# A change to a kernel

A Trainium2 kernel in raw Bass. Each change is traced through the code before it is run; then its result is given, and at the end why.

## The inputs

From the reference program:

~~~python
D_MODEL = 1024
BATCH = 1
SEQ = 512
DEPTH = 2
HEAD_DIM = 64
N_HEADS = D_MODEL // HEAD_DIM
SB_HEADS = N_HEADS // 2
NSA_HEADS = N_HEADS - SB_HEADS
NSA_KV_GROUPS = 2
FOX_HEADS = N_HEADS
CMP_LEN = 32
CMP_STRIDE = 16
SEL_LEN = 64
SEL_TOP = 16
WINDOW = 512
N_BRANCH = 3
Q_BLOCK = 128
ROPE_THETA = 500000.0
ROT_DIM = HEAD_DIM // 4
D_FF = 256 * ((8 * D_MODEL // 3 + 255) // 256)
CONV_WIDTH = 3
NORM_EPS = 1e-6
N_EVEN = (DEPTH + 1) // 2
N_ODD = DEPTH // 2
SB_W = SB_HEADS * HEAD_DIM
NSA_QW = NSA_HEADS * HEAD_DIM
NSA_KVW = NSA_KV_GROUPS * HEAD_DIM
EVEN_SPLITS = (SB_W, SB_W, SB_W, NSA_QW) + (NSA_KVW,) * 6 + (NSA_HEADS * N_BRANCH,)
EVEN_IN = sum(EVEN_SPLITS)
FOX_W = FOX_HEADS * HEAD_DIM
ODD_SPLITS = (FOX_W, FOX_W, FOX_W, FOX_HEADS)
ODD_IN = sum(ODD_SPLITS)
DEPTH_2 = 1
CTX_LEN = 256
GRID_W = 64
NA_HEADS = 8
NA_WIDTH = NA_HEADS * HEAD_DIM
NA_WIN_ROWS = 8
NA_WIN_COLS = 16
GM_GROUPS = 8
GM_CHUNK = 128
GM_WIDTH = D_MODEL // 2
PEER_HEADS = 8
EPS = 1e-6
def setup_inputs(seed=0):
    out = dict(first_inputs(seed))
    for name, value in second_inputs(seed + 1).items():
        if name != "x":
            out[name + "_2"] = value
    return out
def setup_inputs(seed=0):
    import zlib
    import numpy as np
    out = dict(_drawn_inputs(seed))
    spreads = {}
    factors = {'attn_norm': 2.957,
     'ev_cmp_pos_k': 8.0,
     'ffn_conv_b': 3.838,
     'final_norm': 2.691,
     'ctx_2': 6.579,
     'c_ctx_2': 4.355,
     'ada_b_2': 3.747,
     'norm1_g_2': 8.0,
     'norm2_g_2': 192.842,
     'na_rpb_2': 200.0,
     'gm_ln_g_2': 64.0,
     'gm_bs_2': 34.594,
     'w_proj_a_2': 2.861,
     'final_g_2': 178.181}
    for name, (base, spread) in spreads.items():
        noise = np.random.default_rng([zlib.crc32(name.encode()), seed]).standard_normal(out[name].shape)
        drawn = base * np.exp(spread * noise) if base else spread * noise
        out[name] = jnp.asarray(drawn.astype(out[name].dtype))
    for name, factor in factors.items():
        out[name] = (out[name] * factor).astype(out[name].dtype)
    return out
~~~

## The kernel

This version passes the check below. Parts that the changes do not touch are left out, as marked.

~~~python
import itertools
from contextlib import ExitStack
import numpy as np
import concourse.bass as bass
from concourse import mybir
F32 = mybir.dt.float32
F32R = mybir.dt.float32r
U32 = mybir.dt.uint32
ALU = mybir.AluOpType
ACT = mybir.ActivationFunctionType
AX = mybir.AxisListType
P = 128
D = 1024
KT = D // P
# ... lines 15 to 28 left out
HK = 128
# ... lines 30 to 36 left out
G_TOK = 32
TD = T - P
G_BATCH = TD // G_TOK
PEER_GROUPS = 16
AHEAD = 6
FILLS = {n: a for a, n in enumerate((0, 2, 3, 5, 6, 8))}
SCALE = 0.125
# ... lines 44 to 67 left out
    def next(self, *event):
        self.n += self.step
        if event:
            self.marks[event] = self.n
        return self.sem, self.step
    def mark(self, *event):
        self.marks[event] = self.n
    def here(self):
        return self.sem, self.n
    def at(self, *event):
        return self.sem, self.known[event] if self.known else 1
class Bank:
    def __init__(self, table, signals):
        self.known, self.signals, self.marks = table.get("taken", {}), signals, {}
    def taken(self, u, signal):
        self.marks[u] = (signal.name, signal.n)
    def at(self, u):
        name, n = self.known.get(u, ("act_done", 1))
        return self.signals[name].sem, n
def program(nc, io, table):
    top = ExitStack()
    te, ve, sc, gp, sy = nc.tensor, nc.vector, nc.scalar, nc.gpsimd, nc.sync
# ... lines 90 to 95 left out
    w_hi_made, w_lo_made, w_used = signal("weights_hi"), signal("weights_lo"), signal("weights_used")
    bank_of = Bank(table, signals)
    def sb(stack, name, shape, dt=F32):
        return stack.enter_context(nc.sbuf_tensor(name, shape, dt))
    bank = [top.enter_context(nc.psum_tensor(f"bank{b}", [P, 512], F32)) for b in range(8)]
    lin = bank[0:2]
# ... lines 102 to 140 left out
    def fetch_weights(U):
        for u in U:
            src, s = units[u], raw_slot[u]
            if raw_before[u] is not None:
                sy.wait_ge(*w_lo_made.at(raw_before[u]))
            sy.dma_start(w_raw[s][:, 0:width(u)], io[src][fetched[src]]).then_inc(*w_in[s].next(u))
            fetched[src] += 1
    def take(n, fetch=True):
        a = taken_units[0]
        taken_units[0] += n
        U = list(range(a, a + n))
        if fetch:
            fetch_weights(U)
        return U
    def width(u):
        return FFH * P if units[u] == "w11" else D
    def split_hi(u):
        if u < n_units:
            s, n = u % 2, width(u)
            sc.wait_ge(*w_in[raw_slot[u]].at(u))
            if u >= 2:
                sc.wait_ge(*w_used.at(u - 2))
            sc.activation(w_hi[s][:, 0:n], w_raw[raw_slot[u]][:, 0:n], ACT.Copy).then_inc(*w_hi_made.next(u))
    def split_lo(u):
        if u < n_units:
            s, n = u % 2, width(u)
            ve.wait_ge(*w_hi_made.at(u))
            ve.tensor_tensor(w_lo[s][:, 0:n], w_raw[raw_slot[u]][:, 0:n], w_hi[s][:, 0:n], ALU.subtract).then_inc(*w_lo_made.next(u))
# ... lines 169 to 173 left out
    def unit(u, groups, ready=None):
        s = u % 2
        te.wait_ge(*w_hi_made.at(u))
        if u >= 2:
            te.wait_ge(*bank_of.at(u - 2))
        step = 0
        for low in (False, True):
            if low:
                te.wait_ge(*w_lo_made.at(u))
            for out, blocks in groups:
                for k, (w, hi, lo) in enumerate(blocks):
# ... lines 185 to 187 left out
                    for wt, moving in (((wl, hi),) if low else ((wh, hi), (wh, lo))):
                        m = te.matmul(out, wt, moving, start=(not low and k == 0 and moving is hi), stop=(low and k == len(blocks) - 1))
                        step += 1
                        if low and out is groups[-1][0] and k == len(blocks) - 1:
                            m.then_inc(*w_used.next(u))
                        if step % 3 == 0:
                            yield
    def run(steps, n=1 << 30):
        for _ in range(n):
            if next(steps, "ended") == "ended":
                break
# ... lines 199 to 209 left out
    def loaded(name):
        return signal(name, 16)
# ... lines 212 to 261 left out
    def rstd_scalar(name):
# ... lines 263 to 265 left out
        sc.activation(ny[:, :], t_bank[1][:, :], ACT.Copy).then_inc(*act.next(name, "rstd"))
# ... lines 267 to 350 left out
    def twin_norm(name, ctx_name, before, squares, cx, hc_hi, hc_lo):
# ... lines 352 to 379 left out
        def scalar():
# ... lines 381 to 385 left out
            sc.activation(ny[:, :], s_bank[1][:, :], ACT.Copy).then_inc(*act.next("final", "rstd"))
# ... lines 387 to 425 left out
    def out_scalar(name, U, then=None, gain=None):
# ... lines 427 to 433 left out
    def out_vector(name, U, then=None, gain=None, by=None, beside=None):
        for n, u in enumerate(U):
# ... lines 436 to 438 left out
            ve.wait_ge(*w_used.at(u))
            if by is None:
                ve.tensor_tensor(x[:, n, :], lin[u % 2][:, :], x[:, n, :], ALU.add).then_inc(*dve.next(name, "x", n))
            else:
                ve.scalar_tensor_tensor(x[:, n, :], lin[u % 2][:, :], by(n), x[:, n, :], ALU.mult, ALU.add).then_inc(*dve.next(name, "x", n))
# ... lines 444 to 446 left out
    def out_proj(name, before, hi, lo, then, gain=None, by=None):
        U = take(KT)
# ... lines 449 to 487 left out
    def nsa(norm_name, st, o_hi, o_lo):
        names = ("gates", "k_cmp", "v_cmp", "k_sel", "k_win", "v_sel", "v_win")
        U, UQ = dict(zip(names, take(7))), take(4)
# ... lines 491 to 590 left out
        def first_vector():
            def take_made(name):
                u = U[name]
                ve.wait_ge(*w_used.at(u))
                n = 24 if name == "gates" else P
                scaled(made[name][:, :], lin[u % 2][0:n, :], n).then_inc(*dve.next("made", name))
# ... lines 597 to 639 left out
            ve.wait_ge(*w_used.at(UQ[0]))
# ... lines 641 to 644 left out
        slots = 4 * TT * 3
# ... lines 646 to 700 left out
        def scalar():
            after(sc, "nsa projections")
            for g in range(slots + 3):
                m, b, p, i, w = place(g)
                if 2 <= g < slots + 2:
                    m2, b2, p2, i2, w2 = place(g - 2)
                    for hh in range(2):
# ... lines 708 to 711 left out
                        sc.activation(PT[hh][b2][0:n, 0:(w2 + P - 1) // P, :], t_bank[hh][0:n, 0:max(w2, P)].rearrange("p (j q) -> p j q", q=P),
                                      ACT.Copy).then_inc(*act.next("nsa moved", hh, g - 2))
# ... lines 714 to 721 left out
                if g >= 3 and (g - 3) % 12 == 11:
                    p2 = (g - 3) // 12
                    sc.wait_ge(*pe.at("nsa sums", 1, g - 3))
                    sc.activation(o_hi[:, 4 + p2, :], o_banks[p2 % 2][:, :], ACT.Copy).then_inc(*act.next("nsa out", p2))
        def vector():
            ve.wait_ge(*pool.at("masks"))
            for g in range(slots + 3):
# ... lines 729 to 751 left out
                if g < slots:
                    if p < 3 and g % 12 == 2:
                        split_lo(UQ[p + 1] + 1)
                    if p < 3 and g % 12 == 9:
                        ve.wait_ge(*w_used.at(UQ[p + 1]))
# ... lines 757 to 781 left out
    def pair_scalar(U, buffers, s, name, p):
# ... lines 783 to 789 left out
        turned(v[s][:, :, :], lin[U[2] % 2], TT).then_inc(*act.next(name, "ready", p))
        bank_of.taken(U[2], act)
    def pair_tensor(U, buffers, name, p):
# ... lines 793 to 796 left out
        turn(vT, lin[U[2] % 2], TT).then_inc(*pe.next(name, "v turned", p))
        yield
    def pair_vector(U, buffers, s, name, p, gain=None, flip=False):
        q, k, v, vT = buffers
        for n, dst in enumerate((q[s], k[s], vT)):
# ... lines 802 to 804 left out
            ve.wait_ge(*w_used.at(U[n]))
            to = dst[:, ::-1] if flip and n else dst[:, :]
            if n == 0 and gain is not None:
                ve.scalar_tensor_tensor(dst[:, :], lin[U[n] % 2][:, :], gain, ny[:, :], ALU.mult, ALU.mult).then_inc(*dve.next(name, "q", p))
            else:
                scaled(to, lin[U[n] % 2][:, :]).then_inc(*dve.next(name, "qkv"[n], p))
# ... lines 811 to 813 left out
    def stick(before, st, o_hi, o_lo):
        U = [take(3) for _ in range(4)]
# ... lines 816 to 828 left out
        def tensor():
            after(te, before)
            run(pair_tensor(U[0], buffers, "sb", 0))
            for m in range(steps + 2):
# ... lines 833 to 835 left out
                if i == 0:
                    more = pair_tensor(U[p + 1], buffers, "sb", p + 1) if p < 3 else iter(())
# ... lines 838 to 867 left out
        def scalar():
# ... lines 869 to 872 left out
            for m in range(steps + 2):
# ... lines 874 to 876 left out
                if i == 0:
                    more = pair_scalar(U[p + 1], buffers, (p + 1) % 2, "sb", p + 1) if p < 3 else iter(())
# ... lines 879 to 889 left out
                if m >= 2:
                    for hh in range(2):
                        sc.wait_ge(*pe.at("sb turned", hh, m - 2))
                        sc.activation(PT[hh][m % 2][:, 0:i2 + 1, :], t_bank[hh][:, 0:(i2 + 1) * P].rearrange("p (j q) -> p j q", q=P),
                                      ACT.Copy).then_inc(*act.next("sb moved", hh, m - 2))
# ... lines 895 to 906 left out
                if m >= 2 and i2 == TT - 1:
                    sc.wait_ge(*pe.at("sb sums", 1, m - 2))
                    sc.activation(o_hi[:, p2, :], o_banks[p2 % 2][:, :], ACT.Copy).then_inc(*act.next("sb out", p2))
        def vector():
# ... lines 911 to 915 left out
            for m in range(steps + 2):
# ... lines 917 to 919 left out
                if i == 0:
                    more = pair_vector(U[p + 1], buffers, (p + 1) % 2, "sb", p + 1, flip=True) if p < 3 else iter(())
# ... lines 922 to 952 left out
    def modulation(layer, before, st):
        RING = 4
# ... lines 955 to 995 left out
    def ffn(layer, norm_name, before, st, then, gain=None):
# ... lines 997 to 1015 left out
        def scalar():
            for half, (U, V) in enumerate(halves):
                for f in range(FFH):
# ... lines 1019 to 1033 left out
                    sc.activation(g_hi[:, f, :], gf[:, :], ACT.Copy).then_inc(*act.next(name, "g hi", half, f))
# ... lines 1035 to 1047 left out
        def vector():
            products = products_vector()
            for half, (U, V) in enumerate(halves):
                for f in range(FFH):
# ... lines 1052 to 1062 left out
                    ve.wait_ge(*w_used.at(ua))
                    ve.wait_ge(*dve.here())
                    scaled(a_in[:, 2:T + 2], lin[ua % 2][:, :]).then_inc(*dve.next(name, "a", half, f))
# ... lines 1066 to 1076 left out
                    ve.wait_ge(*w_used.at(ub))
                    scaled(bn[:, :], lin[ub % 2][:, :]).then_inc(*dve.next(name, "b", half, f))
# ... lines 1079 to 1109 left out
    def fox(norm_name, before, st, o_hi, o_lo):
        uf = take(1)[0]
        U = [take(3) for _ in range(8)]
# ... lines 1113 to 1131 left out
        def tensor():
# ... lines 1133 to 1136 left out
            turn(vT, lin[U[0][2] % 2], TT).then_inc(*pe.next("fx", "v turned", 0))
            for m in range(steps + 1):
                p, i = divmod(m, TT)
                kw = (i + 1) * P
                if i == 0:
                    more = pair_tensor(U[p + 1], buffers, "fx", p + 1) if p < 7 else iter(())
# ... lines 1143 to 1174 left out
        def scalar():
# ... lines 1176 to 1190 left out
            turned(v[0][:, :, :], lin[U[0][2] % 2], TT).then_inc(*act.next("fx", "ready", 0))
            bank_of.taken(U[0][2], act)
            for m in range(steps + 1):
                p, i = divmod(m, TT)
                kw = (i + 1) * P
                if i == 0:
                    more = pair_scalar(U[p + 1], buffers, (p + 1) % 2, "fx", p + 1) if p < 7 else iter(())
                if m:
                    p2, i2 = divmod(m - 1, TT)
                    for hh in range(2):
                        sc.wait_ge(*pe.at("fx turned", hh, m - 1))
                        sc.activation(PT[hh][(m - 1) % 2][:, 0:i2 + 1, :], t_bank[hh][:, 0:(i2 + 1) * P].rearrange("p (j q) -> p j q", q=P),
                                      ACT.Copy).then_inc(*act.next("fx moved", hh, m - 1))
# ... lines 1204 to 1211 left out
                if m and i == 0:
                    sc.wait_ge(*pe.at("fx sums", 1, m - 1))
                    sc.activation(o_hi[:, p2, :], o_banks[p2 % 2][:, :], ACT.Copy).then_inc(*act.next("fx out", p2))
        def vector():
# ... lines 1216 to 1220 left out
            ve.wait_ge(*w_used.at(uf))
            scaled(z[:, :], lin[uf % 2][:, :]).then_inc(*dve.next("fx f"))
            bank_of.taken(uf, dve)
            ve.wait_ge(*w_used.at(U[0][0]))
            ve.scalar_tensor_tensor(q[0][:, :], lin[U[0][0] % 2][:, :], -SCALE, ny[:, :], ALU.mult, ALU.mult).then_inc(*dve.next("fx", "q", 0))
# ... lines 1226 to 1237 left out
            ve.wait_ge(*w_used.at(U[0][1]))
            scaled(k[0][:, :], lin[U[0][1] % 2][:, :]).then_inc(*dve.next("fx", "k", 0))
            bank_of.taken(U[0][1], dve)
            split_lo(U[0][2] + 1)
            ve.wait_ge(*w_used.at(U[0][2]))
            scaled(vT[:, :], lin[U[0][2] % 2][:, :]).then_inc(*dve.next("fx", "v", 0))
# ... lines 1244 to 1246 left out
            for m in range(steps + 1):
                p, i = divmod(m, TT)
                kw = (i + 1) * P
                if i == 0:
                    more = pair_vector(U[p + 1], buffers, (p + 1) % 2, "fx", p + 1, -SCALE) if p < 7 else iter(())
# ... lines 1252 to 1286 left out
    def neighbour(norm_name, before, st, y_hi, y_lo, hc_hi, hc_lo):
        U = [take(3) for _ in range(4)]
# ... lines 1289 to 1308 left out
        def pair_tensor_ctx(p):
# ... lines 1310 to 1322 left out
            turn(vT, lin[U[p][2] % 2], TT).then_inc(*pe.next("na v turned", p))
# ... lines 1324 to 1326 left out
        def pair_scalar_ctx(p):
# ... lines 1328 to 1331 left out
            for n, dst in enumerate((q[s][:, :], k[s][:, local], vT[:, local])):
# ... lines 1333 to 1337 left out
                sc.wait_ge(*w_used.at(u))
                sc.activation(dst.rearrange("p (c r) -> p c r", c=DH), by_column(lin[u % 2][:, :]), ACT.Copy,
                              scale=1.0 if n else -SCALE).then_inc(*act.next("na", "qkv"[n], p))
                if n:
                    sc.activation((k[s] if n == 1 else vT)[:, NA_CTX:], x_bank[:, (n - 1) * CTX:n * CTX], ACT.Copy).then_inc(*act.next("na ctx", n, p))
# ... lines 1343 to 1346 left out
            turned(v[s][:, 0:TT, :], lin[U[p][2] % 2], TT).then_inc(*act.next())
# ... lines 1348 to 1356 left out
        def tensor():
            run(pair_tensor_ctx(0))
            for m in range(steps + 1):
                p, i = divmod(m, TT)
                if i == 0:
                    more = pair_tensor_ctx(p + 1) if p < 3 else iter(())
# ... lines 1363 to 1391 left out
        def scalar():
# ... lines 1393 to 1396 left out
            for m in range(steps + 1):
                p, i = divmod(m, TT)
                if i == 0:
                    more = pair_scalar_ctx(p + 1) if p < 3 else iter(())
# ... lines 1401 to 1415 left out
                if m and i == 0:
                    p2 = p - 1
                    sc.wait_ge(*pe.at("na sums", 1, m - 1))
                    sc.activation(y_hi[:, p2, :].rearrange("p (r c) -> p r c", c=DH), by_row(o_bank[:, :]), ACT.Copy).then_inc(*act.next("na out", p2))
        def vector():
            after(ve, before)
            run(pair_vector_ctx(0))
            for m in range(steps + 1):
                p, i = divmod(m, TT)
                if i == 0:
                    more = pair_vector_ctx(p + 1) if p < 3 else iter(())
# ... lines 1427 to 1469 left out
    def gating(before, st, y_hi, y_lo):
        V, U = take(CT), take(CT)
# ... lines 1472 to 1512 left out
        def scalar():
# ... lines 1514 to 1517 left out
            for k, u in enumerate(V):
                split_hi(u + 1)
                sc.wait_ge(*w_used.at(u))
                sc.activation(gv[:, k, :], lin[u % 2][:, :], ACT.Gelu_apprx_tanh).then_inc(*act.next("gv", k))
                bank_of.taken(u, act)
            def gelu_u(k):
                u = U[k]
                split_hi(u + 1)
                sc.wait_ge(*w_used.at(u))
                sc.activation(gu[:, k, :], lin[u % 2][:, :], ACT.Gelu_apprx_tanh).then_inc(*act.next("gu", k))
# ... lines 1528 to 1536 left out
            sc.wait_ge(*w_used.at(U[2]))
            sc.activation(gu[:, 2, :], lin[U[2] % 2][:, :], ACT.Gelu_apprx_tanh).then_inc(*act.next("gu", 2))
# ... lines 1539 to 1542 left out
            for n in range(TT):
                sc.wait_ge(*pe.at("gv turned", n))
                sc.activation(vn[:, n, :], t_bank[n % 2][:, :], ACT.Copy).then_inc(*act.next("vn", n))
            for k in range(CT):
                sc.wait_ge(*dve.at("gm mixed", k))
                sc.activation(y_hi[:, k, :], mix[k % 2][:, :], ACT.Copy).then_inc(*act.next("gm hi", k))
        def vector():
# ... lines 1550 to 1558 left out
            split_lo(U[1] + 1)
            split_lo(U[2] + 1)
# ... lines 1561 to 1566 left out
            split_lo(U[3] + 1)
# ... lines 1568 to 1582 left out
    def merge(before, st, a_hi, a_lo, b_hi, b_lo, m_hi, m_lo):
        U = [take(3) for _ in range(KT)]
# ... lines 1585 to 1587 left out
        def tensor():
            after(te, before)
            for n, (ua, ub, uc) in enumerate(U):
# ... lines 1591 to 1594 left out
                run(unit(uc, [(lin[uc % 2][:, :], [(k, a_hi[:, k, :], a_lo[:, k, :]) for k in range(CT)]),
                              (x_bank[:, :], [(CT + k, b_hi[:, k, :], b_lo[:, k, :]) for k in range(CT)])]))
        def scalar():
            after(sc, before)
            sc.preload_act_table_set("sigmoid_and_others")
            for n, (ua, ub, uc) in enumerate(U):
                for name, u, dst in (("ga", ua, ga), ("gb", ub, gb)):
                    split_hi(u + 1)
                    sc.wait_ge(*w_used.at(u))
                    if n:
                        sc.wait_ge(*dve.at("merged", n - 1))
                    sc.activation(dst[:, :], lin[u % 2][:, :], ACT.Sigmoid).then_inc(*act.next(name, n))
                    bank_of.taken(u, act)
                split_hi(uc + 1)
                sc.wait_ge(*dve.at("merged", n))
                sc.activation(m_hi[:, n, :], mm[:, :], ACT.Copy).then_inc(*act.next("m hi", n))
        def vector():
            after(ve, before)
            for n, (ua, ub, uc) in enumerate(U):
                for u in (ua, ub, uc):
                    split_lo(u + 1)
                ve.wait_ge(*w_used.at(uc))
                ve.wait_ge(*act.at("gb", n))
                ve.tensor_tensor(ga[:, :], lin[uc % 2][:, :], ga[:, :], ALU.mult).then_inc(*dve.next("merge a", n))
                bank_of.taken(uc, dve)
# ... lines 1620 to 1628 left out
    u_dram = nc.dram_tensor("hidden_ahead", (AHEAD * H8, P, TD), F32).ap()
    g_dram = nc.dram_tensor("expert_weights", (G_BATCH, P, HK, G_TOK), F32).ap()
    u_out = [signal(f"u_out{b}", 16) for b in range(2)]
    g_out = [signal(f"g_out{b}", 16) for b in range(2)]
    dense = slice(P, T)
    hd_blocks = [(k, h_hi[:, k, dense], h_lo[:, k, dense]) for k in range(KT)]
    def hd_unit(u):
        return unit(u, [(lin[u % 2][:, 0:TD], hd_blocks)])
    def ahead_scalar(U, stage, first):
        for n, u in enumerate(U, first):
            b = n % 2
            split_hi(u + 1)
            yield
            sc.wait_ge(*w_used.at(u))
            if n >= 2:
                sc.wait_ge(*u_out[b].at(n - 2))
            sc.activation(stage[b][:, :], lin[u % 2][:, 0:TD], ACT.Copy).then_inc(*act.next("ahead", n))
            bank_of.taken(u, act)
            sc.wait_ge(*act.here())
            sc.dma_start(u_dram[n], stage[b][:, :]).then_inc(*u_out[b].next(n))
# ... lines 1649 to 1662 left out
    def keys(before, st, vals, index, work):
        U = take(16)
# ... lines 1665 to 1667 left out
        keys_in = loaded("keys_in")
# ... lines 1669 to 1681 left out
        def scalar():
            after(sc, before)
            sc.dma_start(keysT[:, :, :], io["keys"]).then_inc(*keys_in.next("in"))
            for j in range(17):
                if j < 16:
                    u = U[j]
                    split_hi(u + 1)
                    sc.wait_ge(*w_used.at(u))
                    if j >= 2:
                        sc.wait_ge(*pe.at("key scores", j - 2))
                    sc.activation(qT[j % 2][:, :], lin[u % 2][:, :], ACT.Copy).then_inc(*act.next("query", j))
                    bank_of.taken(u, act)
                if j:
# ... lines 1695 to 1698 left out
                    sc.activation(ps[b][:, :, :], t_bank[b][:, :].rearrange("p (n k) -> p n k", n=TT), ACT.Copy).then_inc(*act.next("key scores", j - 1))
# ... lines 1700 to 1719 left out
    def combine(before, st, vals, index, work, stage, gT, iT, jT, less_g, less_i, own_h, own_g, own_e, first_rows):
        U = take(32)
# ... lines 1722 to 1736 left out
        slot16_in = loaded("slot16_in")
        def turn_res(i):
            te.wait_ge(*dve.at("slots", i))
            if i >= 2:
                te.wait_ge(*act.at("slots", i - 1))
            for n in range(3):
                m = te.transpose(t_bank[0][:, n * P:(n + 1) * P], res[i % 2][:, n, :], ident[:, :])
            m.then_inc(*pe.next("slots", i))
        def tensor():
            after(te, before)
            for n, u in enumerate(U):
                run(hd_unit(u))
# ... lines 1749 to 1757 left out
        def take_res(i):
            sc.wait_ge(*pe.at("slots", i))
            for n, dst, scale in ((0, gT, 1.0), (1, iT, 1.0), (2, jT, 1.0), (0, less_g, -1.0), (1, less_i, -1.0)):
                sc.activation(dst[:, (i - 1) * P:i * P], t_bank[0][:, n * P:(n + 1) * P], ACT.Copy, scale=scale).then_inc(*act.next("slots", i))
        def scalar():
# ... lines 1763 to 1765 left out
            more = ahead_scalar(U, stage, 0)
# ... lines 1767 to 1769 left out
            run(more, 14)
            sc.wait_ge(*pe.at("whole h"))
            for half in range(2):
                sc.activation(own_h[:, half * KT // 2:(half + 1) * KT // 2, :], o_banks[half][:, :].rearrange("p (k c) -> p k c", c=P), ACT.Copy).then_inc(*act.next("own h"))
            exp(0)
            run(more, 16)
            exp(1)
            run(more, 16)
            exp(2)
            run(more)
# ... lines 1780 to 1783 left out
        def vector():
# ... lines 1785 to 1787 left out
            def finish(i):
# ... lines 1789 to 1797 left out
                ve.tensor_reduce(r[:, 2, :], o3[1], AX.X, ALU.add).then_inc(*dve.next("slots", i))
                ve.wait_ge(*dve.here())
                if i == 0:
                    ve.scalar_tensor_tensor(own_f[:, :], r[:, 1, :], float(P), r[:, 2, :], ALU.mult, ALU.add).then_inc(*dve.next())
                    ve.wait_ge(*dve.here())
                    ve.tensor_copy(own_e[:, :], own_f[:, :]).then_inc(*dve.next("own e"))
                    ve.tensor_copy(own_g[:, :], r[:, 0, :]).then_inc(*dve.next("own g"))
                    ve.wait_ge(*dve.here())
            o3 = [o[:, :, :, :].rearrange("p h k a -> p (h k) a") for o in oh]
            for i in range(TT):
# ... lines 1808 to 1825 left out
                for n, (at, by) in enumerate(((32, -8.0), (48, -4.0), (64, -3.0))):
# ... lines 1827 to 1841 left out
                if i == 3:
                    ve.wait_ge(*pe.at("slots", 1))
# ... lines 1844 to 1862 left out
                        o = oh[1][:, heads, :, :]
                        gp.wait_ge(*dve.at("places", 1, i))
                        gp.tensor_tensor(o, o, idxf[:, heads, 1, :].unsqueeze(2).to_broadcast([P, 4, K16, K16]), ALU.mult).then_inc(*pool.next("picked", i))
        tensor()
        scalar()
        vector()
# ... lines 1869 to 1875 stand in the diff
        B = [sb(st, f"oneB{b}", [P, 4, P]) for b in range(HOLD)]
        G = [sb(st, f"G{b}", [P, HK, G_TOK]) for b in range(2)]
        away = [sb(st, f"away{b}", [P, P]) for b in range(2)]
        iota_in = loaded("iota_in")
        banks = s_bank + t_bank
        groups = TD // 4
# ... lines 1882 to 1889 stand in the diff
                if s >= 4:
                    te.wait_ge(*act.at("G", s - 4))
# ... lines 1892 to 1898 stand in the diff
            more = ahead_scalar(U, stage, 32)
            sc.wait_ge(*iota_in.at("in"))
            def last_one(s):
                if s < groups:
                    t = 4 * s + 3
                    if s >= HOLD:
# ... lines 1905 to 1907 left out
                    sc.activation(away[s % 2][:, :], iota[:, :], ACT.Abs, bias=less_i[:, t:t + 1]).then_inc(*act.next())
                    sc.wait_ge(*act.here())
                    sc.activation(A[s % HOLD][:, 3, :], away[s % 2][:, :], ACT.Relu, scale=less_g[:, t:t + 1],
                                  bias=gT[:, t:t + 1]).then_inc(*act.next("last one A", s))
            for s in range(3):
                last_one(s)
# ... lines 1914 to 1920 stand in the diff
                last_one(s + 3)
                sc.wait_ge(*pe.at("G", s))
                sc.activation(G[half][:, :, grp * 4:grp * 4 + 4], banks[s % 4][:, :].rearrange("p (t i) -> p i t", t=4),
                              ACT.Copy).then_inc(*act.next("G", s))
                if grp == G_TOK // 4 - 1:
                    sc.wait_ge(*act.here())
                    sc.dma_start(g_dram[batch], G[half][:, :, :]).then_inc(*g_out[half].next(batch))
            run(more)
        def vector():
            after(ve, before)
            ve.wait_ge(*iota_in.at("in"))
            for s in range(groups):
                if s >= HOLD:
                    ve.wait_ge(*pe.at("G", s - HOLD))
                for n in range(3):
                    t = 4 * s + n
                    ve.tensor_scalar(A[s % HOLD][:, n, :], iota[:, :], iT[:, t:t + 1], gT[:, t:t + 1], ALU.is_equal, ALU.mult).then_inc(*dve.next("one A", s))
                if s % 2 == 0:
                    ve.tensor_tensor(B[s % HOLD][:, :, :], iota[:, :].unsqueeze(1).to_broadcast([P, 4, P]),
# ... lines 1940 to 1947 stand in the diff
            gp.wait_ge(*iota_in.at("in"))
            for s in range(1, groups, 2):
                if s >= HOLD:
                    gp.wait_ge(*pe.at("G", s - HOLD))
                for n in range(4):
                    t = 4 * s + n
                    gp.tensor_scalar(B[s % HOLD][:, n, :], iota[:, :], jT[:, t:t + 1], None, ALU.is_equal).then_inc(*pool.next("one B", s))
        tensor()
        scalar()
# ... lines 1957 to 1962 stand in the diff
        n = 0
        for c in range(SLOTS // CHUNK + 1):
            for kind, chunk in (("u", c), ("v", c - 1)):
                if 0 <= chunk < SLOTS // CHUNK:
                    for slot in range(chunk * CHUNK, (chunk + 1) * CHUNK):
                        yield n, kind, slot
                        n += 1
    def fetch_row(ring, own_e, n, kind, slot):
        if n >= RING:
            gp.wait_ge(*dve.at("own row", n - RING))
        gp.indirect_dma_start(ring[n % RING][:, :], None, io["u_rows" if kind == "u" else "v_rows"],
                              bass.IndirectOffsetOnAxis(ap=own_e[:, slot:slot + 1], axis=0)).then_inc(*rows_in[n % RING].next(n))
    def first_rows(ring, own_e):
# ... lines 1976 to 1982 stand in the diff
            if n in FILLS:
                ahead.append(take(KT, False))
        Gin = sb(st, "Gin", [P, G_BATCH, H8, G_TOK])
        af = [hf[j][:, 0:TD] for j in range(2)]
        e_parts = [[sb(st, f"e_{n}{b}", [P, KT, TD], F32R) for n in ("hi", "lo")] for b in range(2)]
        quarters = [sb(st, f"ahead{s}", [P, 2, TD]) for s in range(2)]
        own_a = sb(st, "own_a", [P, SLOTS])
        own_w = sb(st, "own_w", [P, SLOTS])
        own_y = sums[:, :].rearrange("p (k c) -> p k c", c=P)
        g_in = [loaded(f"G_in{half}") for half in range(2)]
        quarter_in = [loaded(f"ahead_in{s}") for s in range(2)]
        fetches = 2 * SLOTS
        room, start = [], 5
        for n in range(len(whole)):
# ... lines 1997 to 2001 left out
        def fetch_g(g, half, last):
            if last is not None:
                sy.wait_ge(*dve.at("weighted", last, KT // 2 * half + KT // 2 - 1))
            i = slice(KT // 2 * half, KT // 2 * (half + 1))
            sy.dma_start(Gin[:, :, i, :].rearrange("p b i t -> p b (i t)"),
                         g_dram[:, :, g * H8 + i.start:g * H8 + i.stop, :].rearrange("b p i t -> p b (i t)")).then_inc(*g_in[half].next(g))
        def fetch_ahead(a, q):
            if a < AHEAD:
                if q >= 2:
                    sy.wait_ge(*act.at("gelu", a, 2 * q - 3))
                elif a:
                    sy.wait_ge(*act.at("gelu", a - 1, 2 * q + 5))
                at = a * KT + 2 * q
                sy.dma_start(quarters[q % 2][:, :, :], u_dram[at:at + 2, :, :].rearrange("u p t -> p u t")).then_inc(*quarter_in[q % 2].next(a, q))
        def out_units(V, g, hi, lo):
            blocks = [(k, hi[:, k, :], lo[:, k, :]) for k in range(KT)]
            for n, u in enumerate(V):
                run(unit(u, [(lin[u % 2][:, 0:TD], blocks)], (lambda k: dve.at("e", g, k)) if n == 0 else None))
                if g == PEER_GROUPS - 1 and n == 0:
                    te.wait_ge(*dve.at("own row", fetches - 1))
                    for k in range(KT):
                        m = te.transpose(s_bank[k // 4][:, k % 4 * P:(k % 4 + 1) * P], own_y[:, k, :], ident[:, :])
# ... lines 2024 to 2029 stand in the diff
                out_units(V, g, *e_parts[0])
                if n in FILLS:
                    out_units(ahead[FILLS[n]], FILLS[n], *e_parts[1])
        order = []
        def gelu(g, j, src):
# ... lines 2035 to 2038 left out
        def hidden_hi(g, j, hi):
            sc.wait_ge(*dve.at("weighted", g, j))
            sc.activation(hi[:, j, :], af[j % 2], ACT.Copy).then_inc(*act.next("e hi", g, j))
        def hidden_lo(g, j, hi, lo, own, n):
# ... lines 2043 to 2047 left out
            run(own, n)
            ve.wait_ge(*act.at("e hi", g, j))
            ve.tensor_tensor(lo[:, j, :], f, hi[:, j, :], ALU.subtract).then_inc(*dve.next("e", g, j))
        def fill_scalar(a, j):
            if j == 0 and a:
                sc.wait_ge(*w_used.at(ahead[a - 1][KT - 1]))
            if j % 2 == 0:
                sc.wait_ge(*quarter_in[j // 2 % 2].at(a, j // 2))
            gelu(a, j, quarters[j // 2 % 2][:, j % 2, :])
            hidden_hi(a, j, e_parts[1][0])
        def own_scalar():
            for n, kind, slot in own_rows():
                if kind == "u" and slot % CHUNK == CHUNK - 1:
                    now = slice(slot + 1 - CHUNK, slot + 1)
                    sc.wait_ge(*dve.at("own row", n))
                    sc.activation(own_w[:, now], own_a[:, now], ACT.Gelu_apprx_tanh).then_inc(*act.next("own gelu", slot))
                yield
        def own_vector():
            for n, kind, slot in own_rows():
                row = ring[n % RING][:, :].rearrange("p (k c) -> p k c", c=P)
                if kind == "v" and slot % CHUNK == 0:
                    now = slice(slot, slot + CHUNK)
                    ve.wait_ge(*act.at("own gelu", slot + CHUNK - 1))
                    ve.tensor_tensor(own_w[:, now], own_w[:, now], own_g[:, now], ALU.mult).then_inc(*dve.next())
                    ve.wait_ge(*dve.here())
                ve.wait_ge(*rows_in[n % RING].at(n))
                if kind == "u":
                    ve.scalar_tensor_tensor(row, row, 1.0, own_h[:, :, :], ALU.mult, ALU.mult,
                                            accum_out=own_a[:, slot:slot + 1]).then_inc(*dve.next("own row", n))
                elif slot == 0:
                    ve.tensor_scalar(own_y, row, own_w[:, 0:1], None, ALU.mult).then_inc(*dve.next("own row", n))
                else:
                    ve.wait_ge(*dve.at("own sum", slot - 1))
                    ve.scalar_tensor_tensor(own_y, row, own_w[:, slot:slot + 1], own_y, ALU.mult, ALU.add).then_inc(*dve.next("own row", n))
                if kind == "v":
                    dve.mark("own sum", slot)
                yield
# ... lines 2085 to 2090 stand in the diff
            def own_rows_done():
                run(own, used_by(done - 1) - used_by(done - 2))
            for i, (g, U, V) in enumerate(whole):
                for j, u in enumerate(U):
                    split_hi(u + 1)
                    sc.wait_ge(*w_used.at(u))
                    gelu(g, j, lin[u % 2][:, 0:TD])
                    bank_of.taken(u, act)
# ... lines 2099 to 2101 left out
                for n, u in enumerate(V):
                    split_hi(u + 1)
# ... lines 2104 to 2112 left out
                if i in FILLS:
                    for u in ahead[FILLS[i]]:
                        split_hi(u + 1)
                        own_rows_done()
                        done += 1
        def add_out(n, u, g):
            ve.wait_ge(*w_used.at(u))
            ve.scalar_tensor_tensor(x[:, n, dense], lin[u % 2][:, 0:TD], mod[:, 5 * KT + n, 0:1], x[:, n, dense], ALU.mult, ALU.add).then_inc(*dve.next("peer", "x", g, n))
            bank_of.taken(u, dve)
        def add_own():
            ve.wait_ge(*pe.at("own y"))
            for n in range(KT):
                ve.scalar_tensor_tensor(x[:, n, 0:P], s_bank[n // 4][:, n % 4 * P:(n % 4 + 1) * P], mod[:, 5 * KT + n, 0:1], x[:, n, 0:P],
# ... lines 2126 to 2131 stand in the diff
                for j, u in enumerate(U):
                    split_lo(u + 1)
                    if i == 0 and j == 0:
                        run(own, start)
                    hidden_lo(g, j, *e_parts[0], own, used_by(done) - used_by(done - 1))
                    done += 1
                for n, u in enumerate(V):
                    split_lo(u + 1)
                    if i in FILLS:
                        hidden_lo(FILLS[i], n, *e_parts[1], own, used_by(done) - used_by(done - 1))
                    else:
                        run(own, used_by(done) - used_by(done - 1))
# ... lines 2144 to 2148 left out
                if i in FILLS:
                    for n, u in enumerate(ahead[FILLS[i]]):
                        split_lo(u + 1)
                        run(own, used_by(done) - used_by(done - 1))
                        done += 1
                        add_out(n, u, FILLS[i])
        def sync():
# ... lines 2156 to 2166 stand in the diff
                if i:
                    fetch_weights(U)
                fetch_weights(V[:2])
                if i in FILLS:
                    a = FILLS[i]
                    fetch_g(a, 0, g)
# ... lines 2173 to 2177 left out
                    fetch_weights(ahead[a][:1])
                    fetch_g(g + 1, 0, a)
                    fetch_weights(ahead[a][1:2])
                    fetch_ahead(a + 1, 0)
                    fetch_weights(ahead[a][2:4])
                    fetch_ahead(a + 1, 1)
                    fetch_g(g + 1, 1, a)
                    fetch_weights(ahead[a][4:])
# ... lines 2186 to 2192 left out
        def gpsimd():
            rows = itertools.islice(own_rows(), RING, None)
            for n, kind, slot in rows:
                fetch_row(ring, own_e, n, kind, slot)
            after(gp, before)
            gp.wait_ge(*pe.at("own y"))
# ... lines 2199 to 2219 left out
    with ExitStack() as st:
        o_hi = sb(st, "o_hi", [P, KT, T], F32R)
        o_lo = sb(st, "o_lo", [P, KT, T], F32R)
        with ExitStack() as s2:
            nsa("attn0", s2, o_hi, o_lo)
        with ExitStack() as s2:
            stick("nsa", s2, o_hi, o_lo)
# ... lines 2227 to 2229 left out
    with ExitStack() as st:
        o_hi = sb(st, "fo_hi", [P, KT, T], F32R)
        o_lo = sb(st, "fo_lo", [P, KT, T], F32R)
        with ExitStack() as s2:
            fox("attn1", "ffn0", s2, o_hi, o_lo)
        out_proj("od_out", "fox", o_hi, o_lo, "ffn_norm1", ffn_gain[1])
    with ExitStack() as st:
        cx = sb(st, "ctx_x", [P, KT, CTX])
        cx_in = loaded("ctx_in")
# ... lines 2239 to 2242 left out
        with ExitStack() as s2:
            ffn(1, "ffn_norm1", "od_out", s2, "final")
        ya = [sb(st, f"ya{p}", [P, CT, T], F32R) for p in range(2)]
        with ExitStack() as s2:
            hc_hi = sb(s2, "hc_hi", [P, KT, CTX], F32R)
            hc_lo = sb(s2, "hc_lo", [P, KT, CTX], F32R)
            twin_norm("norm1", "ctx", "ffn1", "final", cx, hc_hi, hc_lo)
            neighbour("norm1", "ctx", s2, *ya, hc_hi, hc_lo)
        yb = [sb(st, f"yb{p}", [P, CT, T], F32R) for p in range(2)]
        with ExitStack() as s2:
            gating("neighbour", s2, *yb)
        with ExitStack() as s2:
            m_hi = sb(s2, "m_hi", [P, KT, T], F32R)
            m_lo = sb(s2, "m_lo", [P, KT, T], F32R)
            merge("gating", s2, *ya, *yb, m_hi, m_lo)
            out_proj("out2", "merge", m_hi, m_lo, "norm2", by=lambda n: mod[:, 2 * KT + n, 0:1])
    norm("norm2", "out2", "norm2", lambda k: scaled_g[:, 2, k:k + 1], lambda k: mod[:, 3 * KT + k, 0:1])
    with ExitStack() as st:
        ring = [sb(st, f"own_row{r}", [P, D]) for r in range(RING)]
        own = sb(st, "own_h", [P, KT, P]), sb(st, "own_g", [P, HK]), sb(st, "own_e", [P, HK], U32)
        s1 = ExitStack()
        stage = [sb(s1, f"u_stage{b}", [P, TD]) for b in range(2)]
        slots = [sb(s1, n, [P, TD]) for n in ("gT", "iT", "jT", "less_g", "less_i")]
        with ExitStack() as s2:
            tops = sb(s2, "pvals", [P, TT, 16, K16]), sb(s2, "pindex", [P, TT, 16, K16], U32)
            work = [sb(s2, f"pwork{j}", [P, 256]) for j in range(2)]
            with ExitStack() as s3:
# ... lines 2270 to 2278 stand in the diff
    found = {name: s.marks for name, s in signals.items()}
    found["taken"] = bank_of.marks
    top.close()
    return found
def units_of(w, blocks=KT):
# ... lines 2284 to 2331 left out
def layout(a):
# ... lines 2333 to 2365 left out
    U = a["peer_u_2"][0].reshape(PEER_GROUPS, 8, P, KT, P).transpose(0, 1, 4, 3, 2).reshape(PEER_GROUPS, 8, P, D)
    V = a["peer_v_2"][0].reshape(PEER_GROUPS, 8, P, KT, P).transpose(0, 3, 2, 1, 4).reshape(PEER_GROUPS, 8, P, D)
    u8.append(U[:AHEAD].reshape(-1, P, D))
    for n, g in enumerate(range(AHEAD, PEER_GROUPS)):
# ... lines 2370 to 2391 left out
    for n, key in enumerate(("ev_cmp_w_k", "ev_cmp_w_v")):
# ... lines 2393 to 2422 left out
~~~

## The check

Each version is built for the chip and then run in the instruction-level simulator with its race detector on. The run must end, and the outputs must be finite and agree with the reference within bounds. A version can fail by a data race, a semaphore race, a deadlock, NaN or inf, wrong values, a read of memory that it has not written, or a refusal by the build. The simulator fills memory that was never written with NaN and refuses most reads of bytes that still belong to an earlier tile.

## Change 1, to the kernel above

~~~diff
--- before.py
+++ after.py
@@ -1869,7 +1869,7 @@
         gpsimd()
         ended("combine")
     def scatter(before, st, stage, gT, iT, jT, less_g, less_i):
-        U = take(16)
+        U, late = take(14), take(2)
         iota = sb(st, "iota", [P, P])
         HOLD = 5
         A = [sb(st, f"oneA{b}", [P, 4, P]) for b in range(HOLD)]
@@ -1882,8 +1882,8 @@
         def tensor():
             after(te, before)
             for s in range(groups):
-                if s % 6 == 0:
-                    more = hd_unit(U[s // 6])
+                if s % 7 == 0:
+                    more = hd_unit(U[s // 7])
                 te.wait_ge(*dve.at("one A", s))
                 te.wait_ge(*act.at("last one A", s))
                 te.wait_ge(*(pool if s % 2 else dve).at("one B", s))
@@ -1892,7 +1892,8 @@
                 for n in range(4):
                     m = te.matmul(banks[s % 4][:, n * P:(n + 1) * P], B[s % HOLD][:, n, :], A[s % HOLD][:, n, :], start=True, stop=True)
                 m.then_inc(*pe.next("G", s))
-                run(more, (2, 1, 1, 2, 1, 2)[s % 6])
+                run(more, 2 if s % 7 == 0 else 1)
+            run(more)
         def scalar():
             after(sc, before)
             sc.dma_start(iota[:, :], tabs("iota", P)).then_inc(*iota_in.next("in"))
@@ -1914,7 +1915,7 @@
             for s in range(groups):
                 batch, grp = divmod(s, G_TOK // 4)
                 half = batch % 2
-                if s % 6 == 2 or s >= 6 and s % 6 == 1:
+                if s % 7 == 2 or s >= 7 and s % 7 == 1:
                     run(more, 1)
                 if grp == 0 and batch >= 2:
                     sc.wait_ge(*g_out[half].at(batch - 2))
@@ -1940,8 +1941,8 @@
                                      jT[:, 4 * s:4 * s + 4].unsqueeze(2).to_broadcast([P, 4, P]), ALU.is_equal).then_inc(*dve.next("one B", s))
                 if s == 7:
                     ve.wait_ge(*w_lo_made.at(U[0]))
-                if s % 6 == 1 and s >= 6:
-                    split_lo(U[s // 6 - 1] + 1)
+                if s % 7 == 1 and s >= 7:
+                    split_lo(U[s // 7 - 1] + 1)
             split_lo(U[-1] + 1)
         def gpsimd():
             after(gp, before)
@@ -1957,6 +1958,7 @@
         vector()
         gpsimd()
         ended("scatter")
+        return late
     SLOTS, CHUNK, RING = HK, 8, 8
     rows_in = [signal(f"rows_in{r}", 16) for r in range(RING)]
     def own_rows():
@@ -1976,7 +1978,7 @@
         gp.wait_ge(*dve.at("own e"))
         for n, kind, slot in itertools.islice(own_rows(), RING):
             fetch_row(ring, own_e, n, kind, slot)
-    def experts(before, st, ring, own_h, own_g, own_e):
+    def experts(before, st, ring, own_h, own_g, own_e, late):
         whole, ahead = [], []
         for n, g in enumerate(range(AHEAD, PEER_GROUPS)):
             whole.append((g, take(KT, False), take(KT, False)))
@@ -2024,6 +2026,8 @@
                     m.then_inc(*pe.next("own y"))
         def tensor():
             after(te, before)
+            for u in late:
+                run(hd_unit(u))
             for n, (g, U, V) in enumerate(whole):
                 for u in U:
                     run(hd_unit(u))
@@ -2085,6 +2089,13 @@
         def scalar():
             after(sc, before)
             sc.preload_act_table_set("gelu_apprx_tanh_and_others")
+            for b, u in enumerate(late):
+                split_hi(u + 1)
+                sc.wait_ge(*w_used.at(u))
+                sc.activation(quarters[b][:, 0, :], lin[u % 2][:, 0:TD], ACT.Copy).then_inc(*act.next("ahead", KT * AHEAD - 2 + b))
+                bank_of.taken(u, act)
+                sc.wait_ge(*act.here())
+                sc.dma_start(u_dram[KT * AHEAD - 2 + b], quarters[b][:, 0, :]).then_inc(*u_out[b].next(KT * AHEAD - 2 + b))
             own = own_scalar()
             run(own, start)
             done = 0
@@ -2126,6 +2137,8 @@
                                         ALU.mult, ALU.add).then_inc(*dve.next())
         def vector():
             after(ve, before)
+            for u in late:
+                split_lo(u + 1)
             own = own_vector()
             done = 0
             for i, (g, U, V) in enumerate(whole):
@@ -2156,11 +2169,12 @@
             fetch_weights(whole[0][1][:5])
             after(sy, before)
             for b in range(2):
-                sy.wait_ge(*u_out[b].at(KT * AHEAD - 2 + b))
                 sy.wait_ge(*g_out[b].at(G_BATCH - 2 + b))
             fetch_g(AHEAD, 0, None)
             fetch_g(AHEAD, 1, None)
             fetch_weights(whole[0][1][5:])
+            for b in range(2):
+                sy.wait_ge(*u_out[b].at(KT * AHEAD - 2 + b))
             fetch_ahead(0, 0)
             fetch_ahead(0, 1)
             for i, (g, U, V) in enumerate(whole):
@@ -2270,9 +2284,9 @@
                 keys("norm2", s3, *tops, work)
             combine("keys", s2, *tops, work, stage, *slots, *own, lambda: first_rows(ring, own[2]))
         with ExitStack() as s2:
-            scatter("combine", s2, stage, *slots)
+            late = scatter("combine", s2, stage, *slots)
         s1.close()
-        experts("scatter", st, ring, *own)
+        experts("scatter", st, ring, *own, late)
     y_out = signal("y_out", 16)
     norm_out("final_g", "peer", "peer", lambda k: col("final_g", k), y_out)
     assert taken_units[0] == n_units
~~~

### Trace

1. The diff, hunk by hunk:
 - `scatter` takes 14 units plus `late` (2) instead of 16.
 - The PE stride goes from 6 to 7, with `run(more, 2 if s % 7 == 0 else 1)` and a trailing `run(more)`.
 - The scalar and vector strides also go from 6 to 7. `scatter` returns `late`.
 - `experts` gets `late`: the PE runs two `hd_unit`s, scalar evacuates them into `quarters[b][:, 0, :]` and stores `u_dram[46]` and `[47]` on `u_out[b]`, and vector adds two `split_lo`s.
 - In sync, the `u_out` waits move from before the first two `fetch_g` calls to just before `fetch_ahead`.
 - The call sites pass `late`.

2. Unit order. Both `take` calls fetch, so units leave sync in the old sequence: 14, 2, then `whole[0]`. `fetched[src]` and raw slots follow unit number and are unchanged.

3. PE stride. With T = 512, TD = 384 and groups = 96, so `s // 7` reaches 13 at s = 91, which is exactly 14 units. `hd_unit` has 8 blocks: 16 high and 8 low matmuls, 24 steps, 8 yields. A full period gives 2 + 6 = 8 calls, and the 24th matmul, with its `w_used` increment, precedes the eighth yield. The last unit gets 2 + 4 = 6 calls over s = 91..95, and `run(more)` finishes it. All 14 complete.

4. Scalar and vector stride. The old pattern of two calls per unit fits a second yield after the store in `ahead_scalar`; that line is left out.
 - On that reading, s = 2 makes hi of U[1], s = 8 evacuates U[0], s = 9 makes hi of U[2], and so on.
 - s = 86 makes hi of U[13], s = 92 evacuates U[12] (n = 44), s = 93 makes hi of late[0], and the final `run(more)` evacuates U[13] (n = 45).
 - Vector makes lo of U[1] at s = 8 and of U[13] at s = 92, then late[0] after the loop. The PE needs U[1]'s lo at s = 11 (its sixth call) and U[13]'s at s = 95.
 
 Every producer comes earlier, so no cycle appears here.

5. Late units as a possible deadlock. Scalar runs `split_hi(late[1])`, which needs `w_used` of U[13], then waits on `w_used` of late[0]. Late[0] has hi and lo from scatter. `split_hi(late[1] + 1)` needs `w_used` of late[0]. Vector makes lo of late[1] and of the first expert unit. Bank waits point at U[12] and U[13], then at late[0]. Sync's early `[:5]` fetch may depend on lo made by vector in `experts`, and no printed wait there makes vector's two splits depend on sync's later instructions. The chain closes.

6. Could `u_out` be met by the wrong increments? The DMA for 46 is issued without the former `u_out[0].at(44)` wait, so two DMAs may share one semaphore. The remaining wait is `at(46)`, the full total on that semaphore, and no wait on `at(44)` is left. Only all increments together reach the total, so no wait is ambiguous.

7. Data of late units. `quarters[b]` is written by scalar, `sc.wait_ge(*act.here())` precedes the store, and sync waits `u_out[b]` at 46 and 47 before `fetch_ahead(0, 0)` and `(0, 1)`. DRAM read-after-write and reuse of `quarters` by that load are ordered.

8. What else did the moved `u_out` wait protect? `stage` lives in `s1`, which closes before `experts`; the first tensor `experts` places is `Gin`, on the same stack `st`.
 - After `ring` and `own`, `s1` held `stage` (2 × 1536 = 3072 bytes) and five slot tensors (7680): 10752 bytes in all.
 - `Gin` is 12 × 8 × 32 × 4 = 12288 bytes from the same start if space freed by the stack is reused. It covers both `stage` buffers.

 Stores 44 and 45 read `stage[0]` and `stage[1]`. Store 45 is issued in scatter's final `run(more)`, after the last `g_dram` store at s = 95.

9. Does something else make `fetch_g(AHEAD, 0, None)` follow those reads? With `last` None it has no wait of its own. Before it, sync has `after(sy, before)` and `g_out[b].at(G_BATCH - 2 + b)`. The body of `after` is left out; the old explicit `u_out` wait indicates that it does not carry DMA completions. An activation's increment would only show that the copy into `stage` finished, not that the DMA out did. `g_out` counts other transfers, issued earlier than store 45. The Trainium skill's DMA page says that completion is not ordered between DMAs and that only the full semaphore increment shows a DMA finished. Thus the write into `Gin` and the read of `stage[1]` by store 45 are unordered. In the old code the totals for 46 and 47 included stores 44 and 45.

10. The new scalar write to `quarters`. Offsets from the same start:
 - `e_parts` takes four tensors of 8 × 384 × 4 = 12288, or 49152, so `quarters[0]` begins at 12288 + 49152 = 61440 and its first half ends at 62976.
 - In scatter, `iota` (512) starts at 10752, A and B take 20480, and `G[0]` begins at 31744. `G[1]` covers 48128 to 64512.

 So `quarters[0][:, 0, :]` lies inside `G[1]`, the source of the batch 11 store. Scalar issued that store, yet has no `g_out[1].at(11)` wait before the late activation; only sync waits on it. Being issued on the same queue does not show that the DMA has finished reading. This is a second unordered write-after-read. `quarters[1]` begins at 64512, over `away`, which only scalar used.

11. Operand legality: ScalarE reads PSUM and writes fp32 SBUF, and issues its DMA as the existing stores do. Nothing there is refused.

12. Weighing: arithmetic, splits and semaphore totals hold. Two reuses of freed memory have lost, or never had, a DMA-completion wait: `Gin` over `stage`, and `quarters[0]` over `G[1]`. Both are missing on every schedule, so the race detector should meet one even if the timing happens to be harmless. The reservation is the unseen `after` and the allocator's reuse. The forecast is a data race.

Verdict before the run: it fails with a data race (chance of passing: 9 in 100).

### Result

The version read memory that it had not written, or went out of bounds.

~~~text
RuntimeError: Attempt to read data for sbuf tensor G1 (id: 262) accessed memory that's potentially conflicting with
  - ahead0 (line 99, 
~~~

## Trying a fix

Step 10 found it: G1 is the batch 11 store's source, ahead0 is `quarters[0]`; the message is cut after line 99. Scalar needs the `g_out` totals. Step 9's `Gin` needs stores 44 and 45 waited for in sync, and in scalar too, keeping that count clear of 46 and 47.

~~~diff
--- before.py
+++ after.py
@@ -2090,4 +2090,7 @@
             after(sc, before)
             sc.preload_act_table_set("gelu_apprx_tanh_and_others")
+            for b in range(2):
+                sc.wait_ge(*g_out[b].at(G_BATCH - 2 + b))
+                sc.wait_ge(*u_out[b].at(KT * AHEAD - 4 + b))
             for b, u in enumerate(late):
                 split_hi(u + 1)
@@ -2171,4 +2174,5 @@
             for b in range(2):
                 sy.wait_ge(*g_out[b].at(G_BATCH - 2 + b))
+                sy.wait_ge(*u_out[b].at(KT * AHEAD - 4 + b))
             fetch_g(AHEAD, 0, None)
             fetch_g(AHEAD, 1, None)
~~~

The late copies now follow both final `g_dram` reads, and the first write to `Gin` follows both `stage` reads. All awaited stores are issued in scatter, so no cycle arises. Increments for 46 and 47 come after those counted for 44 and 45, which makes the two early totals unambiguous. No space is added. The remaining risk is an unseen overlap or wait in the left-out lines around the expert units. Chance of passing: 85 in 100.

The patched version passed the check.

The run confirms that the patched version passes; it was not run on a chip. The three waits were tested only together, so the `stage` hunk is not proven alone. The patch cures the fault with slightly more order than needed: the late copies do not touch `G[0]`, yet scalar waits for `g_out[0]`, and all its waits precede `split_hi(late[0] + 1)`. The late units stay in `experts`. Both `fetch_g` calls wait for stores 44 and 45 again.

## Why change 1 failed

The rule that decides the case is the check's own: it refuses most reads of a tile's bytes once another tile has written them, as `ahead0` did here while the batch 11 store still read `G1`. Before the change `quarters` was first written by the sync load, after sync's `g_out` waits, and `Gin` after its `u_out` waits.

A chip could be harmed too: by the Trainium skill's DMA page only the full semaphore increment shows completion, so hidden values could reach `g_dram` as weights (not run).

The trace in hindsight. Step 12 went wrong at "the race detector should meet one". Step 10 had already found the reported pair, with correct bytes and the missing `g_out[1].at(11)` wait. What was not checked is which rule meets it first: the check also "refuses most reads of bytes that still belong to an earlier tile", and its tracking of which tile owns the bytes is what spoke here.

The second fault, `Gin` over `stage` in steps 8 and 9, is not in the message and was not run alone. The patched version waits for stores 44 and 45 in sync before the first `fetch_g`. Stores 46 and 47 still use `u_out`, but scalar issues them only after its own wait for 44 and 45. Their increments are therefore ordered after those that sync's wait counts, and cannot stand in for them.

The counts in steps 3, 8 and 10 hold on recount, and those in step 4 hold on its reading of the left-out line in `ahead_scalar`.

To carry over. When a change makes an engine write earlier into a buffer placed over a closed scope's tiles, lay out the bytes and look for a wait on every DMA still reading the old tile, on that engine or on another whose wait the write is ordered after. When such a pair is found in this simulator, weigh its refusal over tile ownership before naming a data race.
